# A change to a kernel

A Trainium2 kernel in Tile. Each change is traced through the code before it is run; then its result is given, and at the end why.

## The inputs

From the reference program:

~~~python
D_MODEL = 1024
BATCH = 1
SEQ = 1024
DEPTH = 1
SSM_HEADS = 16
SSM_HEAD_DIM = 64
SSM_WIDTH = SSM_HEADS * SSM_HEAD_DIM
SSM_GROUPS = 2
SSM_STATE = 128
CONV_WIDTH = 4
CHUNK = 128
CONV_DIM = SSM_WIDTH + 2 * SSM_GROUPS * SSM_STATE
ATT_HEADS = 16
ATT_HEAD_DIM = 64
ATT_WIDTH = ATT_HEADS * ATT_HEAD_DIM
Q_BLOCK = 128
MIX_WIDTH = SSM_WIDTH + ATT_WIDTH
D_FF = 4 * D_MODEL
SPLITS = [SSM_WIDTH,
          SSM_WIDTH + CONV_DIM,
          SSM_WIDTH + CONV_DIM + SSM_HEADS,
          SSM_WIDTH + CONV_DIM + SSM_HEADS + ATT_WIDTH,
          SSM_WIDTH + CONV_DIM + SSM_HEADS + 2 * ATT_WIDTH,
          SSM_WIDTH + CONV_DIM + SSM_HEADS + 3 * ATT_WIDTH]
IN_COLS = SPLITS[-1] + ATT_HEADS
DEEPNORM_ALPHA = (2.0 * DEPTH) ** 0.25
DEEPNORM_BETA = (8.0 * DEPTH) ** -0.25
LN_EPS = 1e-5
RMS_EPS = 1e-5
kernel_name = "hymba_ssd_fox_deepnorm_adaln"
_drawn_inputs = setup_inputs
def setup_inputs(seed: int = 0) -> dict:
    key = jax.random.key(seed)
    ks = jax.random.split(key, 24)
    f32 = jnp.float32
    nrm = lambda k, shape, s: jax.random.normal(k, shape, f32) * s
    dt0 = jnp.exp(jax.random.uniform(ks[6], (DEPTH, SSM_HEADS), f32,
                                     np.log(1e-3).astype(np.float32), np.log(1e-1).astype(np.float32)))
    return {
        "x": nrm(ks[0], (BATCH, SEQ, D_MODEL), 1.0),
        "c": nrm(ks[1], (BATCH, D_MODEL), 1.0),
        "w_ada": nrm(ks[2], (DEPTH, D_MODEL, 6 * D_MODEL), 0.5 * D_MODEL ** -0.5),
        "b_ada": nrm(ks[3], (DEPTH, 6 * D_MODEL), 0.01),
        "w_in": nrm(ks[4], (DEPTH, D_MODEL, IN_COLS), D_MODEL ** -0.5),
        "conv_w": nrm(ks[5], (DEPTH, CONV_WIDTH, CONV_DIM), CONV_WIDTH ** -0.5),
        "conv_b": nrm(ks[7], (DEPTH, CONV_DIM), 0.01),
        "dt_bias": dt0 + jnp.log(-jnp.expm1(-dt0)),
        "a_log": jnp.log(jax.random.uniform(ks[8], (DEPTH, SSM_HEADS), f32, 1.0, 16.0)),
        "d_skip": 1.0 + nrm(ks[9], (DEPTH, SSM_HEADS), 0.1),
        "ssm_norm_w": 1.0 + nrm(ks[10], (DEPTH, SSM_WIDTH), 0.05),
        "f_bias": jax.random.uniform(ks[11], (DEPTH, ATT_HEADS), f32, 1.0, 4.0),
        "attn_norm_w": 1.0 + nrm(ks[12], (DEPTH, ATT_WIDTH), 0.05),
        "w_out": nrm(ks[13], (DEPTH, MIX_WIDTH, D_MODEL), DEEPNORM_BETA * MIX_WIDTH ** -0.5),
        "ln1_g": 1.0 + nrm(ks[14], (DEPTH, D_MODEL), 0.05),
        "ln1_b": nrm(ks[15], (DEPTH, D_MODEL), 0.01),
        "w_ff_in": nrm(ks[16], (DEPTH, D_MODEL, D_FF), D_MODEL ** -0.5),
        "w_ff_out": nrm(ks[17], (DEPTH, D_FF, D_MODEL), DEEPNORM_BETA * D_FF ** -0.5),
        "ln2_g": 1.0 + nrm(ks[18], (DEPTH, D_MODEL), 0.05),
        "ln2_b": nrm(ks[19], (DEPTH, D_MODEL), 0.01),
    }
def setup_inputs(seed=0):
    import zlib
    import numpy as np
    out = dict(_drawn_inputs(seed))
    spreads = {}
    factors = {'b_ada': 3.593,
     'conv_b': 8.0,
     'ssm_norm_w': 3.402,
     'attn_norm_w': 3.369,
     'ln1_b': 5.587,
     'ln2_b': 5.694}
    for name, (base, spread) in spreads.items():
        noise = np.random.default_rng([zlib.crc32(name.encode()), seed]).standard_normal(out[name].shape)
        drawn = base * np.exp(spread * noise) if base else spread * noise
        out[name] = __import__('jax').numpy.asarray(drawn.astype(out[name].dtype))
    for name, factor in factors.items():
        out[name] = (out[name] * factor).astype(out[name].dtype)
    return out
~~~

## The kernel

This version passes the check below.

~~~python
from contextlib import ExitStack, contextmanager
import concourse.bass as bass
import concourse.tile as tile
from concourse import mybir
from concourse.masks import make_identity
from concourse._compat import with_exitstack
F32 = mybir.dt.float32
F32R = mybir.dt.float32r
BF16 = mybir.dt.bfloat16
AF = mybir.ActivationFunctionType
ALU = mybir.AluOpType
PSUM = bass.MemoryType.PSUM
DRAM = bass.MemoryType.DRAM
P = 128
D = 1024
T = 1024
KT = D // P
TB = T // P
NH = 16
NPAIR = 8
NF = 32
ALPHA = 2.0 ** 0.25
LN_EPS = 1e-5
RMS_EPS = 1e-5
NEG = -1.0e30
TAPS = None
@with_exitstack
def layer_kernel(ctx, tc, x, xT, c, w_ada, b_ada_t, b_ada, w_in, w_dtf, conv_w, conv_b, dtf_bias,
                 a_log, d_skip, norm_w, w_out, ln1_t, ln_rows, w1, w2, out):
    nc = tc.nc
    def tap(name, t):
        if TAPS is not None and name in TAPS:
            shape = list(t.shape)
            o = nc.dram_tensor(f"tap_{name}", shape, F32, kind="ExternalOutput").ap()
            nc.sync.dma_start(out=o, in_=t)
    cst = ctx.enter_context(tc.tile_pool(name="cst", bufs=1))
    sb = ctx.enter_context(tc.tile_pool(name="sb", bufs=1))
    sm = ctx.enter_context(tc.tile_pool(name="sm", bufs=4))
    ps = ctx.enter_context(tc.tile_pool(name="ps", bufs=1, space=PSUM))
    dr = ctx.enter_context(tc.tile_pool(name="dr", bufs=1, space=DRAM))
    SLOTS = {"hx": 8, "qk": 8, "v": 4, "w": 3, "raw": 2, "P": 5, "pt": 4, "cum": 2, "misc": 3}
    def T4(tag, name, dt=F32, shape=(P, 1024)):
        return sb.tile(list(shape), dt, name=name, tag=tag, bufs=SLOTS[tag])
    def R4(tag, name, shape=(P, 1024)):
        return T4(tag, name, F32R, shape)
    PB = {"mm": 1, "S": 2, "t": 2, "o": 1}
    def PT(tag, name, shape=(P, 512), dt=F32):
        return ps.tile(list(shape), dt, name=name, tag=tag, bufs=PB[tag])
    def mm(o, l, r, start, stop):
        nc.tensor.matmul(o, l, r, start=start, stop=stop)
    def load(o, i):
        return nc.sync.dma_start(out=o, in_=i)
    store = load
    @contextmanager
    def after(ins):
        with tc.issue_after(ins.ins):
            yield
    def split(raw, hi, lo, hi_eng="pool", scale=None, lo_eng="dve"):
        if scale is None:
            if hi_eng == "pool":
                nc.gpsimd.tensor_scalar(hi, raw, 1.0, 1.0, op0=ALU.mult, op1=ALU.mult)
            elif hi_eng == "act":
                nc.scalar.copy(hi, raw)
            else:
                nc.vector.tensor_copy(hi, raw)
            eng = nc.vector if lo_eng == "dve" else nc.gpsimd
            eng.tensor_tensor(lo, raw, hi.bitcast(F32), op=ALU.subtract)
        else:
            nc.scalar.activation(hi, raw, AF.Copy, scale=scale)
            nc.vector.scalar_tensor_tensor(lo, raw, scale, hi.bitcast(F32), op0=ALU.mult, op1=ALU.subtract)
    identf = cst.tile([P, P], F32, name="identf")
    make_identity(nc, identf)
    identb = cst.tile([P, P], BF16, name="identb")
    nc.vector.tensor_copy(identb, identf)
    ones = cst.tile([P, P], F32, name="ones")
    nc.vector.memset(ones, 1.0)
    tri = cst.tile([P, P], F32, name="tri")
    nc.gpsimd.affine_select(tri, ones, pattern=[[1, P]], compare_op=ALU.is_ge, fill=0.0, base=0,
                            channel_multiplier=-1)
    maskf = cst.tile([P, P], F32, name="maskf")
    nc.vector.memset(maskf, 0.0)
    nc.gpsimd.affine_select(maskf, maskf, pattern=[[-1, P]], compare_op=ALU.is_ge, fill=NEG, base=0,
                            channel_multiplier=1)
    maskb = cst.tile([P, P], BF16, name="maskb")
    nc.vector.tensor_copy(maskb, maskf)
    mhalf = cst.tile([P, 8], F32, name="mhalf")
    nc.vector.memset(mhalf, -0.5)
    sgn = cst.tile([P, 32], F32, name="sgn")
    nc.vector.memset(sgn[:, :16], 1.0)
    nc.vector.memset(sgn[:, 16:], -1.0)
    c_sb = cst.tile([P, KT], F32, name="c_sb")
    load(c_sb, c)
    c_act = cst.tile([P, KT], F32, name="c_act")
    nc.scalar.activation(c_act, c_sb, AF.Silu)
    b_t = cst.tile([P, 48], F32, name="b_t")
    load(b_t, b_ada_t)
    SH1, SC1, G1, SH2, SC2, G2 = range(6)
    mod_t = cst.tile([P, 6, KT], F32, name="mod_t")
    def ada_sum(sec, j, tag, name):
        raw = T4(tag, "raw_ada", shape=(P, KT, P))
        load(raw, w_ada[sec * 8 + j])
        nc.gpsimd.tensor_tensor(raw, raw, c_act.unsqueeze(2).broadcast_to([P, KT, P]), op=ALU.mult)
        red = sb.tile([P, P], F32, name="ada_red", tag="q2", bufs=4)
        nc.vector.tensor_reduce(red, raw.rearrange("p k c -> p c k"), axis=mybir.AxisListType.X, op=ALU.add)
        return red
    hT = []
    ADA_TAGS = ["P"] * 5 + ["pt"] * 4 + ["cum"] * 2 + ["P"] * 5
    def h_tile(j):
        pst = PT("t", "ada_ps", (P, 2))
        mm(pst[:, 0:1], ada_sum(SC1, j, ADA_TAGS[2 * j], "r"), ones[:, 0:1], True, True)
        mm(pst[:, 1:2], ada_sum(SH1, j, ADA_TAGS[2 * j + 1], "r"), ones[:, 0:1], True, True)
        nc.vector.scalar_tensor_tensor(mod_t[:, SC1, j:j + 1], pst[:, 0:1], 1.0, b_t[:, 8 + j:9 + j],
                                       op0=ALU.add, op1=ALU.add)
        nc.vector.tensor_tensor(mod_t[:, SH1, j:j + 1], pst[:, 1:2], b_t[:, j:j + 1], op=ALU.add)
        xt = T4("v", "xt")
        load(xt, xT[j * P:(j + 1) * P, :])
        nc.scalar.activation(xt, xt, AF.Identity, scale=mod_t[:, SC1, j:j + 1], bias=mod_t[:, SH1, j:j + 1])
        t = sb.tile([P, 2, T], F32R, name="h_hl", tag="hx", bufs=SLOTS["hx"])
        split(xt, t[:, 0, :], t[:, 1, :], "act")
        hT.append((t[:, 0, :], t[:, 1, :]))
    g_rows = {}
    gsum = {}
    def ada_rest(sec, j):
        red = ada_sum(sec, j, "raw", "r")
        yield
        pst = PT("mm", "adar_ps", (P, P))
        if sec in (G1, G2):
            mm(pst, ones, red, True, True)
            if j == 0:
                gsum[sec] = dr.tile([P, 1024], F32, name=f"grow{sec}")
            g = sb.tile([P, P], F32, name="ada_g", tag="q2", bufs=4)
            nc.vector.tensor_copy(g, pst)
            load(gsum[sec][:, j * P:(j + 1) * P], g)
        else:
            mm(pst[:, 0:1], red, ones[:, 0:1], True, True)
            nc.vector.tensor_tensor(mod_t[:, sec, j:j + 1], pst[:, 0:1], b_t[:, sec * 8 + j:sec * 8 + j + 1], op=ALU.add)
    rest = [(s, j) for s in (SC2, SH2, G2, G1) for j in range(8)]
    pend = []
    def ada_some(n):
        for g in pend:
            next(g, None)
        pend.clear()
        for _ in range(min(n, len(rest))):
            g = ada_rest(*rest.pop(0))
            next(g)
            pend.append(g)
    def w_prep(src, hi_eng="pool", tag="w"):
        raw = T4("raw", "raw_w", shape=(P, KT, P))
        ld = load(raw, src)
        w = []
        for kh in range(2):
            t = R4(tag, "w_hl", (P, 2, 4, P))
            split(raw[:, kh * 4:kh * 4 + 4, :], t[:, 0], t[:, 1], hi_eng)
            w.append(t)
        return w, ld
    def wk_(w, k):
        return w[k // 4][:, 0, k % 4, :], w[k // 4][:, 1, k % 4, :]
    def proj(w, half, M=P, o=None, tag="mm", ks=range(KT)):
        if o is None:
            o = PT(tag, "mm_ps")
        ts = slice(half * 512, half * 512 + 512)
        for k in ks:
            whi, wlo = wk_(w, k)
            mm(o[:M], whi, hT[k][0][:, ts], k == 0, False)
            mm(o[:M], whi, hT[k][1][:, ts], False, False)
            mm(o[:M], wlo, hT[k][0][:, ts], False, k == KT - 1)
        return o
    h_tile(0)
    cw = cst.tile([P, 12, 4], F32, name="cw")
    load(cw, conv_w)
    cb_ = cst.tile([P, 12], F32, name="cb_")
    load(cb_, conv_b)
    dsk = cst.tile([P, 8], F32, name="dsk")
    load(dsk, d_skip)
    nw = cst.tile([P, 16], F32, name="nw")
    load(nw, norm_w)
    l1t = cst.tile([P, 16], F32, name="l1t")
    load(l1t, ln1_t)
    dtfb = cst.tile([P, 32], F32, name="dtfb")
    load(dtfb, dtf_bias.partition_broadcast(P))
    alog = cst.tile([P, 16], F32, name="alog")
    load(alog, a_log.partition_broadcast(P))
    dtf_w = T4("misc", "dtf_w", shape=(P, KT, 32))
    load(dtf_w, w_dtf)
    dtf_t = R4("misc", "dtf_hl", (P, 2, KT, 32))
    split(dtf_w, dtf_t[:, 0], dtf_t[:, 1], "dve")
    ZI, XI, QI, KI, VI = 0, 8, 20, 28, 36
    w_first = [w_prep(w_in[XI + 8], "dve")[0]]
    for j in range(1, KT):
        h_tile(j)
    dtf_raw = T4("misc", "dtf_raw")
    for half in range(2):
        o = proj([dtf_t[:, :, 0:4, :], dtf_t[:, :, 4:8, :]], half, 32, tag=("mm", "o")[half])
        nc.vector.tensor_copy(dtf_raw[:32, half * 512:half * 512 + 512], o[:32])
    tp = PT("t", "t_ps", (P, 8, 32))
    for b in range(TB):
        nc.tensor.transpose(tp[:, b, :], dtf_raw[:32, b * P:(b + 1) * P], identf[:32, :32])
    dtn = cst.tile([P, 8, 32], F32, name="dtn")
    nc.vector.tensor_tensor(dtn, tp, dtfb.unsqueeze(1).broadcast_to([P, 8, 32]), op=ALU.add)
    nc.vector.tensor_tensor(dtn, dtn, sgn.unsqueeze(1).broadcast_to([P, 8, 32]), op=ALU.mult)
    wk = T4("misc", "wk", shape=(P, 4, 256))
    u, s_, s2, q_ = (wk[:, i, :] for i in range(4))
    av = dtn.rearrange("p a b -> p (a b)")
    nc.vector.scalar_tensor_tensor(u, av, -1.0, av, op0=ALU.mult, op1=ALU.min)
    nc.scalar.activation(u, u, AF.Exp)
    nc.vector.tensor_scalar(s_, u, 2.0, None, op0=ALU.add)
    nc.vector.reciprocal(s_, s_)
    nc.vector.tensor_tensor(s_, s_, u, op=ALU.mult)
    nc.vector.tensor_tensor(s2, s_, s_, op=ALU.mult)
    nc.vector.tensor_scalar(q_, s2, 1.0 / 15.0, None, op0=ALU.mult)
    for n in (13, 11, 9, 7, 5, 3):
        nc.vector.scalar_tensor_tensor(q_, q_, 1.0 / n, s2, op0=ALU.add, op1=ALU.mult)
    nc.vector.scalar_tensor_tensor(q_, q_, 1.0, s_, op0=ALU.add, op1=ALU.mult)
    nc.vector.tensor_scalar(u, av, 0.0, None, op0=ALU.max)
    nc.vector.scalar_tensor_tensor(av, q_, 2.0, u, op0=ALU.mult, op1=ALU.add)
    an = cst.tile([P, 16], F32, name="an")
    nc.scalar.activation(an, alog, AF.Exp)
    al = cst.tile([P, 8, 32], F32, name="al")
    nc.vector.tensor_scalar(an, an, -1.0, None, op0=ALU.mult)
    nc.vector.tensor_tensor(al[:, :, :16], dtn[:, :, :16], an.unsqueeze(1).broadcast_to([P, 8, 16]), op=ALU.mult)
    nc.vector.tensor_copy(al[:, :, 16:], dtn[:, :, 16:])
    csp = PT("t", "cs_ps", (P, 8, 32))
    mm(csp.rearrange("p a b -> p (a b)"), tri, al.rearrange("p a b -> p (a b)"), True, True)
    ttp = PT("o", "tt_ps", (P, 8, 32))
    mm(ttp.rearrange("p a b -> p (a b)"), ones, al.rearrange("p a b -> p (a b)"), True, True)
    cs = cst.tile([P, 8, 32], F32, name="cs")
    tot = cst.tile([P, 8, 32], F32, name="tot")
    nc.vector.tensor_copy(tot, ttp)
    nc.vector.tensor_copy(cs, csp)
    off = cst.tile([P, 8, 16], F32, name="off")
    nc.vector.tensor_copy(off[:, 0, :], tot[:, 0, 16:])
    for b in range(1, 7):
        nc.vector.tensor_tensor(off[:, b, :], off[:, b - 1, :], tot[:, b, 16:], op=ALU.add)
    nc.vector.tensor_tensor(cs[:, 1:, 16:], cs[:, 1:, 16:], off[:, 0:7, :], op=ALU.add)
    dte = cst.tile([P, 8, 16], F32, name="dte")
    nc.vector.tensor_tensor(dte, tot[:, :, :16], cs[:, :, :16], op=ALU.subtract)
    nc.scalar.activation(dte, dte, AF.Exp)
    etot = cst.tile([P, 8, 16], F32, name="etot")
    nc.scalar.activation(etot, tot[:, :, :16], AF.Exp)
    rows = T4("misc", "rows")
    for hb in range(2):
        rp = PT("t", "r_ps")
        for b in range(4):
            nc.tensor.transpose(rp[:32, b * P:(b + 1) * P], cs[:, hb * 4 + b, :], identf)
        nc.vector.tensor_copy(rows[:32, hb * 512:hb * 512 + 512], rp[:32])
    rowd = dr.tile([32, T], F32, name="rowd")
    load(rowd, rows[:32])
    def conv_tile(i, utag, atag, w=None, pst=None):
        if w is None:
            w, _ = w_prep(w_in[XI + i])
        u = T4(utag, "conv_u")
        a = T4(atag, "conv_a")
        for half in range(2):
            hs = slice(half * 512, half * 512 + 512)
            o = proj(w, half, o=None if pst is None else pst[:, hs], tag=("mm", "o")[half])
            nc.scalar.copy(u[:, hs], o)
            nc.scalar.activation(a[:, hs], o, AF.Identity, bias=cb_[:, i:i + 1], scale=cw[:, i, 3:4])
        for tapi in (2, 1, 0):
            s = 3 - tapi
            nc.vector.scalar_tensor_tensor(a[:, s:], u[:, :T - s], cw[:, i, tapi:tapi + 1], a[:, s:],
                                           op0=ALU.mult, op1=ALU.add)
        nc.scalar.activation(a, a, AF.Silu)
        return a
    def z_tile(i):
        w, _ = w_prep(w_in[ZI + i])
        z = T4("qk", "z_s")
        for half in range(2):
            o = proj(w, half, tag=("mm", "o")[half])
            nc.scalar.activation(z[:, half * 512:half * 512 + 512], o, AF.Silu)
        return z
    persist = ["P", "P", "P", "P", "P", "pt"]
    CT, BN, CBM = [], [], []
    def group_prep(g):
        wb = w_first[0] if g == 0 else None
        bT = conv_tile(8 + g, "qk", "qk", wb, PT("S", "b_ps", (P, 1024)) if g == 0 else None)
        cT = conv_tile(10 + g, "qk", persist[3 * g], None, PT("S", "c_ps", (P, 1024)) if g == 0 else None)
        bn = T4(persist[3 * g + 1], "b_nat", shape=(P, 8, P))
        cbm = T4(persist[3 * g + 2], "cbm", shape=(P, 8, P))
        btp = PT("S", "s2_ps", (P, 8, P))
        for b in range(8):
            nc.tensor.transpose(btp[:, b, :], bT[:, b * P:(b + 1) * P], identf)
        nc.scalar.copy(bn, btp)
        cbp = PT("S", "s2_ps", (P, 8, P))
        for b in range(8):
            mm(cbp[:, b, :], bT[:, b * P:(b + 1) * P], cT[:, b * P:(b + 1) * P], True, True)
        nc.vector.tensor_tensor(cbm, cbp, tri.unsqueeze(1).broadcast_to([P, 8, P]), op=ALU.mult)
        CT.append(cT)
        BN.append(bn)
        CBM.append(cbm)
    yd = dr.tile([16, P, T], F32, name="yd")
    def ssd(p, xs, z):
        g = p // 4
        h0 = 2 * p
        xp = PT("S", "s2_ps", (P, 8, P))
        for b in range(8):
            nc.tensor.transpose(xp[:, b, :], xs[:, b * P:(b + 1) * P], identf)
        xc = T4("qk", "xc", shape=(P, 8, 2, 64))
        xd = T4("qk", "xd", shape=(P, 8, 2, 64))
        nc.vector.tensor_tensor(xc, xp.rearrange("p c (h d) -> p c h d", h=2),
                                dtn[:, :, h0:h0 + 2].unsqueeze(3).broadcast_to([P, 8, 2, 64]), op=ALU.mult)
        nc.gpsimd.tensor_tensor(xd, xc, dte[:, :, h0:h0 + 2].unsqueeze(3).broadcast_to([P, 8, 2, 64]), op=ALU.mult)
        stp = PT("S", "s2_ps", (P, 8, P))
        for b in range(7):
            mm(stp[:, b, :], BN[g][:, b, :], xd[:, b, :, :].rearrange("p h d -> p (h d)"), True, True)
        pv = T4("pt", "prev", shape=(P, 8, P))
        nc.vector.memset(pv[:, 0, :], 0.0)
        for b in range(7):
            for h in range(2):
                hs = slice(h * 64, h * 64 + 64)
                nc.vector.scalar_tensor_tensor(pv[:, b + 1, hs], pv[:, b, hs], etot[:, b, h0 + h:h0 + h + 1],
                                               stp[:, b, hs], op0=ALU.mult, op1=ALU.add)
        ea = T4("misc", "ea")
        for h in range(2):
            load(ea[h * 64:h * 64 + 64, :], rowd[h0 + h:h0 + h + 1, :].broadcast_to([64, T]))
        nc.scalar.activation(ea, ea, AF.Exp)
        ydg = PT("S", "s2_ps", (P, 8, P))
        for h in range(2):
            ar = T4("cum", "arow", shape=(P, 8, P))
            load(ar.rearrange("p c l -> p (c l)"), rowd[h0 + h:h0 + h + 1, :].broadcast_to([P, T]))
            sc = T4("v", "scores", shape=(P, 8, P))
            nc.gpsimd.tensor_tensor(sc, ar, cs[:, :, h0 + h:h0 + h + 1].broadcast_to([P, 8, P]), op=ALU.subtract)
            nc.vector.tensor_scalar(sc, sc, 0.0, None, op0=ALU.min)
            nc.scalar.activation(sc, sc, AF.Exp)
            nc.vector.tensor_tensor(sc, sc, CBM[g], op=ALU.mult)
            for b in range(8):
                mm(ydg[h * 64:h * 64 + 64, b, :], xc[:, b, h, :], sc[:, b, :], True, True)
        yo = PT("S", "s2_ps", (P, 8, P))
        for b in range(8):
            mm(yo[:, b, :], pv[:, b, :], CT[g][:, b * P:(b + 1) * P], True, True)
        nc.vector.tensor_tensor(ea, yo.rearrange("p c d -> p (c d)"), ea, op=ALU.mult)
        nc.vector.tensor_tensor(ea, ydg.rearrange("p c d -> p (c d)"), ea, op=ALU.add)
        nc.vector.scalar_tensor_tensor(ea, xs, dsk[:, p:p + 1], ea, op0=ALU.mult, op1=ALU.add)
        if p == 0:
            tap("ssdy0", ea)
        nc.vector.tensor_tensor(ea, ea, z, op=ALU.mult)
        store(yd[p], ea)
    group_prep(0)
    xz = [(conv_tile(0, "qk", "qk"), z_tile(0))]
    for p in range(NPAIR):
        wn = w_prep(w_in[XI + p + 1])[0] if p + 1 < NPAIR else None
        ssd(p, *xz[p])
        if p + 1 < NPAIR:
            xz.append((conv_tile(p + 1, "qk", "qk", wn), z_tile(p + 1)))
        if p == 1:
            group_prep(1)
        ada_some(2)
    marks = {}
    def qkv(p, st):
        ws = [w_prep(w_in[QI + p])]
        for n, idx, scale in (("q", KI + p, 0.125), ("k", VI + p, 1.0), ("v", None, None)):
            w, _ = ws[-1]
            if idx is not None:
                ws.append(w_prep(w_in[idx]))
                marks["w"] = ws[-1][1]
                st[n] = ts = [R4("qk", f"{n}_st") for _ in range(2)]
            else:
                vT = T4("misc", "vT")
                st["v"] = []
            for half in range(2):
                hs = slice(half * 512, half * 512 + 512)
                o = PT("mm" if p or half else "o", "mm_ps")
                proj(w, half, o=o, ks=range(0, 4))
                yield
                proj(w, half, o=o, ks=range(4, 8))
                if idx is not None:
                    e = sm.tile([P, 512], F32, name="qk_e", tag="o_half", bufs=2)
                    nc.scalar.activation(e, o, AF.Copy, scale=scale)
                    for h in range(2):
                        mine = slice(h * 64, h * 64 + 64)
                        other = slice(64 - h * 64, 128 - h * 64)
                        t = ts[h]
                        nc.gpsimd.tensor_scalar(t[mine, hs], e[mine, :], 1.0, 1.0, op0=ALU.mult, op1=ALU.mult)
                        nc.vector.tensor_tensor(t[other, hs], e[mine, :], t[mine, hs].bitcast(F32), op=ALU.subtract)
                else:
                    nc.scalar.copy(vT[:, hs], o)
                yield
        for half in range(2):
            vt = R4("v", "v_s", (P, 4, 2, P))
            o = PT("t", "t_ps", (P, 4, 2, 64))
            for b in range(4):
                nc.tensor.transpose(o[:, b, :, :].rearrange("p h d -> p (h d)"),
                                    vT[:, (half * 4 + b) * P:(half * 4 + b + 1) * P], identf)
            nc.scalar.copy(vt[:, :, :, 0:64], o)
            nc.vector.tensor_tensor(vt[:, :, :, 64:128], o, vt[:, :, :, 0:64].bitcast(F32), op=ALU.subtract)
            st["v"].append(vt)
            yield
    def probs(st, h, g, cum):
        q1, k = st["q"][h], st["k"][h]
        q2 = st["q2"].pop((h, g))
        out = []
        for i in range(2):
            tb = 2 * g + i
            W = (tb + 1) * P
            if g >= 2:
                sp = PT("S", "s_ps", (P, 1024))
                pt = T4("P", "probs")[:, :W]
            elif i == 0:
                sp2 = PT("S", "s_ps", (P, 1024))
                pt2 = T4("P", "probs")
                sp, pt = sp2, pt2[:, :W]
            else:
                sp, pt = sp2[:, 512:], pt2[:, W - P:2 * W - P]
            for s0 in range(0, W, 512):
                s1 = min(W, s0 + 512)
                last = s1 == W
                mm(sp[:, s0:s1], q1[:, tb * P:(tb + 1) * P], k[:, s0:s1], True, False)
                mm(sp[:, s0:s1], q2[:, i * P:(i + 1) * P], k[:, s0:s1], False, not last)
                if last:
                    mm(sp[:, tb * P:W], identb, maskb, False, True)
            m = sm.tile([P, 4], F32, name="m", tag="m", bufs=6)
            nc.vector.tensor_tensor_reduce(out=pt, in0=sp[:, :W], in1=cum[:, :W], op0=ALU.add,
                                           op1=ALU.max, scale=1.0, scalar=-3.0e38, accum_out=m[:, 0:1])
            nc.vector.tensor_scalar(m[:, 1:2], m[:, 0:1], -1.0, None, op0=ALU.mult)
            nc.scalar.activation(pt, pt, AF.Exp, bias=m[:, 1:2], scale=1.0, accum_out=m[:, 2:3])
            nc.vector.reciprocal(m[:, 3:4], m[:, 2:3])
            nc.gpsimd.tensor_scalar(pt, pt, m[:, 3:4], 1.0, op0=ALU.mult, op1=ALU.mult)
            out.append(pt)
        return out
    def swap(st, h, g):
        q1 = st["q"][h]
        t0 = 2 * g * P
        q2 = sb.tile([P, 256], F32R, name="q2", tag="q2", bufs=4)
        store(q2[0:64, :].bitcast(F32), q1[64:128, t0:t0 + 256].bitcast(F32))
        store(q2[64:128, :].bitcast(F32), q1[0:64, t0:t0 + 256].bitcast(F32))
        st.setdefault("q2", {})[h, g] = q2
    def weigh(st, h, g, pts, og):
        for cc in range(g + 1):
            last = cc == g
            n = 384 if last else 512
            tp = PT("t", "t_ps")
            blocks = [(0, 0, 0), (0, 1, 128)] + ([(1, 1, 256)] if last else [(1, 0, 256), (1, 1, 384)])
            for sbi, ti, at in blocks:
                s = 2 * cc + sbi
                nc.tensor.transpose(tp[:, at:at + P], pts[ti][:, s * P:(s + 1) * P], identf)
            hl = R4("pt", "pt_hl", (P, 2, 512))
            nc.scalar.copy(hl[:, 0, :n], tp[:, :n])
            nc.vector.tensor_tensor(hl[:, 1, :n], tp[:, :n], hl[:, 0, :n].bitcast(F32), op=ALU.subtract)
            for sbi in range(2):
                s = 2 * cc + sbi
                lv = st["v"][s // 4][:, s % 4, h, :]
                for e in range(2):
                    if last and sbi == 1:
                        mm(og[:, 128:256], lv, hl[:, e, 256:384], False, e == 1)
                    else:
                        mm(og, lv, hl[:, e, sbi * 256:sbi * 256 + 256], cc == 0 and sbi == 0 and e == 0, False)
    def finish(p, g, o, yT):
        gs = slice(g * 256, g * 256 + 256)
        for h in range(2):
            mine = slice(h * 64, h * 64 + 64)
            other = slice(64 - h * 64, 128 - h * 64)
            ot = sm.tile([P, 256], F32, name="o_half", tag="o_2", bufs=2)
            nc.scalar.copy(ot[mine, :], o[other, h, :])
            nc.vector.tensor_tensor(yT[mine, gs], o[mine, h, :], ot[mine, :], op=ALU.add)
        if g == 3:
            if p == 0:
                tap("yatt0", yT)
            ld = store(yd[8 + p], yT)
            if p == NPAIR - 1:
                marks["last"] = ld
    def mod_row(sec, tag, name):
        g = T4(tag, name)
        bb = T4("v", "b_row")
        load(g, gsum[sec])
        load(bb, b_ada[sec * 1024:(sec + 1) * 1024].unsqueeze(0).broadcast_to([P, 1024]))
        nc.vector.scalar_tensor_tensor(g, g, 1.0, bb, op0=ALU.add, op1=ALU.add)
        return g
    def row(i, tag, name):
        r = T4(tag, name) if tag != "hx" else sb.tile([P, 1024], F32, name=name, tag="hx", bufs=SLOTS["hx"])
        load(r, ln_rows[i:i + 1, :].broadcast_to([P, 1024]))
        return r
    def wout_prep(k, tag):
        raw = T4("raw", "raw_o")
        load(raw, w_out[k * P:(k + 1) * P, :])
        if tag == "hx":
            t = sb.tile([P, 2, 1024], F32R, name="wo_hl", tag="hx", bufs=SLOTS["hx"])
            hi, lo = t[:, 0, :], t[:, 1, :]
        else:
            hi = R4(tag, "wo_hi")
            lo = R4(tag, "wo_lo")
        if k % 2:
            nc.gpsimd.tensor_scalar(raw, raw, nw[:, k:k + 1], 1.0, op0=ALU.mult, op1=ALU.mult)
            split(raw, hi, lo, "act", lo_eng="pool")
        else:
            split(raw, hi, lo, scale=nw[:, k:k + 1])
        return hi, lo
    def y_block(part, tb, rtag):
        raw = T4(rtag, "y_raw", shape=(P, KT, P))
        with after(marks["last"] if "last" in marks else marks["w"]):
            marks["y", part, tb] = load(raw, yd[part * 8:part * 8 + 8, :, tb * P:(tb + 1) * P].rearrange("k p t -> p k t"))
        parts = []
        for kh in range(2):
            t = R4("w" if "last" not in marks else "P", "y_hl", (P, 2, 4, P))
            split(raw[:, kh * 4:kh * 4 + 4, :], t[:, 0], t[:, 1], "act", lo_eng="pool" if part else "dve")
            parts.append(t)
        nc.scalar.activation(raw, raw, AF.Square)
        red = sb.tile([P, P], F32, name="sq_red", tag="q2", bufs=4)
        nc.vector.tensor_reduce(red, raw.rearrange("p k t -> p t k"), axis=mybir.AxisListType.X, op=ALU.add)
        return [parts, red]
    def y_rms(y):
        o = PT("S" if "last" in marks else "t", "rms_ps", (P, 2))
        mm(o[:, 0:1], y[1], ones[:, 0:1], True, True)
        r = sm.tile([P, 2], F32, name="r_rms", tag="r_rms", bufs=4)
        nc.vector.tensor_scalar(r[:, 0:1], o[:, 0:1], 1.0 / 1024.0, RMS_EPS, op0=ALU.mult, op1=ALU.add)
        nc.gpsimd.tensor_tensor(r[:, 1:2], r[:, 0:1], mhalf[:, 0:1], op=ALU.pow)
        y[1] = r[:, 1:2]
    def out_mm(o, y, wo, half, ks):
        ds = slice(half * 512, half * 512 + 512)
        for k in ks:
            yhi, ylo = y[0][k // 4][:, 0, k % 4, :], y[0][k // 4][:, 1, k % 4, :]
            mm(o, yhi, wo[k][0][:, ds], k == 0, False)
            mm(o, yhi, wo[k][1][:, ds], False, False)
            mm(o, ylo, wo[k][0][:, ds], False, k == KT - 1)
    u0d = dr.tile([TB, P, D], F32, name="u0d")
    def out_ssm(part1):
        with after(marks["w"]):
            wo = [wout_prep(k, "hx") for k in range(KT)]
        y = y_block(0, 0, "raw")
        y_rms(y)
        g1row = mod_row(G1, "v", "g1row")
        part1["g1row"] = g1row
        for tb in range(TB):
            u = T4("misc", "u0")
            nxt = None
            for half in range(2):
                ds = slice(half * 512, half * 512 + 512)
                if half == 0:
                    late = "last" in marks
                o = PT(("mm", "o", "t", "t")[(2 * tb + half) % 4] if late else "mm", "mm_ps")
                out_mm(o, y, wo, half, range(0, 4))
                yield
                if half == 0:
                    load(u, x[tb * P:(tb + 1) * P, :])
                    nxt = y_block(0, tb + 1, "raw") if tb + 1 < TB else None
                out_mm(o, y, wo, half, range(4, 8))
                if half == 1 and nxt is not None:
                    y_rms(nxt)
                e = sm.tile([P, 512], F32, name="o_e", tag="o_half", bufs=2)
                nc.vector.scalar_tensor_tensor(e, o, y[1], g1row[:, ds], op0=ALU.mult, op1=ALU.mult)
                nc.vector.scalar_tensor_tensor(u[:, ds], u[:, ds], ALPHA, e, op0=ALU.mult, op1=ALU.add)
                yield
            store(u0d[tb], u)
            y = nxt
            if tb == 3:
                tags = ["qk"] * 4 + ["pt"] * 2 + ["v", "w"]
                with after(marks["y", 0, 4]):
                    part1["wo"] = [wout_prep(8 + k, tags[k]) for k in range(KT)]
    PIECES = {p: (1, 1, 2, 3) for p in range(NPAIR)}
    PIECES[6] = (2, 2, 2, 1)
    PIECES[7] = (0, 1, 3, 4)
    part1 = {}
    sts = [dict() for _ in range(NPAIR)]
    for _ in qkv(0, sts[0]):
        pass
    units = [(p, g, h) for p in range(NPAIR) for g in range(4) for h in range(2)]
    cums = {}
    ys = {}
    def start(unit):
        p, g, h = unit
        if g == 0 and h == 0:
            for hh in range(2):
                cum = T4("cum", "cumrow")
                marks["cum"] = load(cum, rowd[16 + 2 * p + hh:17 + 2 * p + hh, :].broadcast_to([P, T]))
                cums[hh] = cum
            ys[p] = T4("misc", "y_attT")
        return probs(sts[p], h, g, cums[h])
    swap(sts[0], 0, 0)
    swap(sts[0], 1, 0)
    pts = start(units[0])
    fill = None
    ops = None
    for n, (p, g, h) in enumerate(units):
        if g == 0 and h == 0:
            fill = qkv(p + 1, sts[p + 1]) if p + 1 < NPAIR else out_ssm(part1)
        if g == 3 and h == 1 and p + 1 < NPAIR:
            for _ in fill:
                pass
        if n + 2 < len(units):
            p2, g2, h2_ = units[n + 2]
            swap(sts[p2], h2_, g2)
        nxt = start(units[n + 1]) if n + 1 < len(units) else None
        for _ in range(PIECES[p][g]):
            next(fill, None)
        if h == 0:
            ops = PT("o", "o_ps", (P, 2, 256))
        weigh(sts[p], h, g, pts, ops[:, h, :])
        if h == 1:
            finish(p, g, ops, ys[p])
            if g in (1, 3) or p == 7:
                ada_some(2 if p == 6 else 1)
        pts = nxt
    g2t = cst.tile([P, 8], F32, name="g2t")
    b2t = cst.tile([P, 8], F32, name="b2t")
    nc.vector.scalar_tensor_tensor(g2t, mod_t[:, SC2, :], 1.0, l1t[:, 0:8], op0=ALU.add, op1=ALU.mult)
    nc.vector.scalar_tensor_tensor(b2t, mod_t[:, SC2, :], 1.0, l1t[:, 8:16], op0=ALU.add, op1=ALU.mult)
    nc.vector.tensor_tensor(b2t, b2t, mod_t[:, SH2, :], op=ALU.add)
    def norm(u, o=None, act=False):
        st = sm.tile([P, 2, 6], F32, name="bn", tag="bn", bufs=2)
        mv = sm.tile([P, 4], F32, name="mv", tag="mv", bufs=2)
        for i in range(2):
            ds = slice(i * 512, i * 512 + 512)
            if o is not None:
                nc.vector.tensor_tensor(u[:, ds], u[:, ds], o[:, ds], op=ALU.add)
            nc.vector.bn_stats(st[:, i, :], u[:, ds])
        nc.vector.bn_aggr(mv[:, 0:2], st)
        nc.vector.tensor_scalar(mv[:, 2:3], mv[:, 1:2], LN_EPS, None, op0=ALU.add)
        nc.gpsimd.tensor_tensor(mv[:, 3:4], mv[:, 2:3], mhalf[:, 0:1], op=ALU.pow)
        if act:
            nc.vector.scalar_tensor_tensor(mv[:, 2:3], mv[:, 0:1], -1.0, mv[:, 3:4], op0=ALU.mult, op1=ALU.mult)
            nc.scalar.activation(u, u, AF.Identity, bias=mv[:, 2:3], scale=mv[:, 3:4])
        else:
            nc.vector.tensor_scalar(u, u, mv[:, 0:1], mv[:, 3:4], op0=ALU.subtract, op1=ALU.mult)
    for _ in fill:
        pass
    wo = part1["wo"]
    g1row = part1["g1row"]
    x2d = dr.tile([TB, P, D], F32, name="x2d")
    h2 = [[[sb.tile([P, 4, 512], F32R, name="h2_hl", tag="hx", bufs=SLOTS["hx"]) for _ in range(2)]
           for _ in range(2)] for _ in range(2)]
    def to_h2(tb, u):
        ts = slice(tb % 4 * P, (tb % 4 + 1) * P)
        for hb in range(2):
            tp = PT("S", "t_ps")
            ht = sm.tile([P, 4, P], F32, name="h2_t", tag="o_half", bufs=2)
            for b in range(4):
                k = hb * 4 + b
                nc.tensor.transpose(tp[:, b * P:(b + 1) * P], u[:, k * P:(k + 1) * P], identf)
            for b in range(4):
                k = hb * 4 + b
                nc.scalar.activation(ht[:, b, :], tp[:, b * P:(b + 1) * P], AF.Identity, bias=b2t[:, k:k + 1],
                                     scale=g2t[:, k:k + 1])
            hi, lo = h2[tb // 4][hb]
            split(ht, hi[:, :, ts], lo[:, :, ts], "act")
        store(x2d[tb], u)
    y = y_block(1, 0, "cum")
    y_rms(y)
    before = None
    for tb in range(TB):
        ynext = y_block(1, tb + 1, "cum") if tb + 1 < TB else None
        u = T4("misc", "u1")
        load(u, u0d[tb])
        for half in range(2):
            ds = slice(half * 512, half * 512 + 512)
            o = PT(("mm", "o", "t", "t")[(2 * tb + half) % 4], "mm_ps")
            out_mm(o, y, wo, half, range(KT))
            if half == 1 and ynext is not None:
                y_rms(ynext)
            e = sm.tile([P, 512], F32, name="o_e", tag="o_half", bufs=2)
            nc.vector.scalar_tensor_tensor(e, o, y[1], g1row[:, ds], op0=ALU.mult, op1=ALU.mult)
            nc.vector.tensor_tensor(u[:, ds], u[:, ds], e, op=ALU.add)
        norm(u)
        if before is not None:
            to_h2(*before)
        before = (tb, u)
        y = ynext
    to_h2(*before)
    acctags = ["pt"] * 4 + ["P"] * 3 + ["cum"]
    acc = [None] * TB
    with after(marks["y", 1, 7]):
        g2row = mod_row(G2, "cum", "g2row")
    def ff1(f):
        with after(marks["y", 1, 7]):
            w, _ = w_prep(w1[f], tag=("w", "P")[f % 2])
        ahi = R4("qk", "a_hi")
        alo = R4("qk", "a_lo")
        for half in range(2):
            hs = slice(half * 512, half * 512 + 512)
            o = PT(("mm", "t", "o", "t")[(2 * f + half) % 4], "mm_ps")
            for k in range(KT):
                xhi, xlo = (t[:, k % 4, :] for t in h2[half][k // 4])
                whi, wlo = wk_(w, k)
                mm(o, whi, xhi, k == 0, False)
                mm(o, whi, xlo, False, False)
                mm(o, wlo, xhi, False, k == KT - 1)
            r = sm.tile([P, 512], F32, name="ffr", tag="o_half", bufs=2)
            nc.scalar.activation(r, o, AF.Relu)
            nc.gpsimd.tensor_tensor(r, r, r, op=ALU.mult)
            nc.scalar.copy(ahi[:, hs], r)
            nc.vector.tensor_tensor(alo[:, hs], r, ahi[:, hs].bitcast(F32), op=ALU.subtract)
        return ahi, alo
    def w2_prep(f, tag):
        raw = T4("raw", "raw_w2")
        with after(marks["y", 1, 7]):
            load(raw, w2[f * P:(f + 1) * P, :])
        nc.gpsimd.tensor_tensor(raw, raw, g2row, op=ALU.mult)
        hi = R4(tag, "w2_hi")
        lo = R4(tag, "w2_lo")
        split(raw, hi, lo, "act")
        return hi, lo
    groups = [2] * 14 + [4]
    f = 0
    for gi, gf in enumerate(groups):
        final = gi == len(groups) - 1
        a = []
        w = []
        for i in range(gf):
            a.append(ff1(f))
            w.append(w2_prep(f, "v" if i < 2 else "misc" if i == 2 else "w"))
            f += 1
        if final:
            with after(marks["y", 1, 7]):
                ln2g = row(2, "hx", "ln2g")
                ln2b = row(3, "hx", "ln2b")
        for tb in range(TB):
            ts = slice(tb * P, (tb + 1) * P)
            o = PT("S", "s_ps", (P, 1024))
            for half in range(2):
                ds = slice(half * 512, half * 512 + 512)
                for i in range(gf):
                    mm(o[:, ds], a[i][0][:, ts], w[i][0][:, ds], i == 0, False)
                    mm(o[:, ds], a[i][0][:, ts], w[i][1][:, ds], False, False)
                    mm(o[:, ds], a[i][1][:, ts], w[i][0][:, ds], False, i == gf - 1)
            u = acc[tb]
            if gi == 1 and tb == 0:
                with after(marks["y", 1, 7]):
                    ln1g = row(0, "misc", "ln1g")
                    ln1b = row(1, "misc", "ln1b")
                nc.gpsimd.tensor_scalar(ln1g, ln1g, ALPHA, 1.0, op0=ALU.mult, op1=ALU.mult)
                nc.gpsimd.tensor_scalar(ln1b, ln1b, ALPHA, 1.0, op0=ALU.mult, op1=ALU.mult)
            if gi == tb + 1:
                x2 = T4("misc", "x2")
                load(x2, x2d[tb])
                nc.gpsimd.tensor_tensor(x2, x2, ln1g, op=ALU.mult)
                nc.gpsimd.tensor_tensor(x2, x2, ln1b, op=ALU.add)
                nc.gpsimd.tensor_tensor(u, u, x2, op=ALU.add)
            if gi == 0:
                u = acc[tb] = T4(acctags[tb], "ffacc")
                nc.scalar.copy(u, o)
            elif not final:
                nc.vector.tensor_tensor(u, u, o, op=ALU.add)
            else:
                norm(u, o, act=True)
                for hf, eng in enumerate((nc.gpsimd, nc.vector)):
                    ds = slice(hf * 512, hf * 512 + 512)
                    eng.tensor_tensor(u[:, ds], u[:, ds], ln2g[:, ds], op=ALU.mult)
                    eng.tensor_tensor(u[:, ds], u[:, ds], ln2b[:, ds], op=ALU.add)
                    store(out[ts, ds], u[:, ds])
_OUTS = [((1024, 1024), "float32")]
def prepare(inputs):
    import numpy as np
    n = {k: np.asarray(v) for k, v in inputs.items()}
    cc = np.ascontiguousarray
    def cols(w, first, count):
        return w[:, first:first + count * 128].reshape(8, 128, count, 128).transpose(2, 1, 0, 3)
    x = n["x"][0]
    w_in = n["w_in"][0]
    zc, xb, dtc, qc = 0, 1024, 2560, 2576
    fc = qc + 3 * 1024
    order = np.concatenate([cols(w_in, zc, 8), cols(w_in, xb, 12), cols(w_in, qc, 24)], axis=0)
    w_dtf = np.concatenate([w_in[:, dtc:dtc + 16], w_in[:, fc:fc + 16]], axis=1)
    t8 = lambda v: v.reshape(-1, 128).T
    return {
        "x": cc(x),
        "xT": cc(x.T),
        "c": cc(t8(n["c"][0])),
        "w_ada": cc(cols(n["w_ada"][0], 0, 48)),
        "b_ada_t": cc(t8(n["b_ada"][0])),
        "b_ada": cc(n["b_ada"][0]),
        "w_in": cc(order),
        "w_dtf": cc(w_dtf.reshape(8, 128, 32).transpose(1, 0, 2)),
        "conv_w": cc(n["conv_w"][0].reshape(4, 12, 128).transpose(2, 1, 0)),
        "conv_b": cc(t8(n["conv_b"][0])),
        "dtf_bias": cc(np.concatenate([n["dt_bias"][0], n["f_bias"][0]])),
        "a_log": cc(n["a_log"][0]),
        "d_skip": cc(t8(np.repeat(n["d_skip"][0], 64))),
        "norm_w": cc(t8(np.concatenate([n["ssm_norm_w"][0], n["attn_norm_w"][0]]))),
        "w_out": cc(n["w_out"][0]),
        "ln1_t": cc(t8(np.concatenate([n["ln1_g"][0], n["ln1_b"][0]]))),
        "ln_rows": cc(np.stack([n["ln1_g"][0], n["ln1_b"][0], n["ln2_g"][0], n["ln2_b"][0]])),
        "w1": cc(cols(n["w_ff_in"][0], 0, 32)),
        "w2": cc(n["w_ff_out"][0]),
    }
def kernel(**inputs):
    import concourse.bacc as bacc
    from concourse.bass_utils import run_bass_kernel_spmd
    nc = bacc.Bacc("TRN2", target_bir_lowering=False, num_devices=1)
    laid = prepare(inputs)
    arrays, args = {}, []
    for name, a in laid.items():
        arrays[f"in_{name}_dram"] = a
        args.append(nc.dram_tensor(f"in_{name}_dram", a.shape, mybir.dt.from_np(a.dtype), kind="ExternalInput").ap())
    for i, (shape, dtype) in enumerate(_OUTS):
        args.append(nc.dram_tensor(f"out_{i}_dram", shape, F32, kind="ExternalOutput").ap())
    with tile.TileContext(nc, schedule_with_timeline_sim=True) as tc:
        layer_kernel(tc, *args)
    r = run_bass_kernel_spmd(nc, [arrays], core_ids=[0])
    return r.results[0]["out_0_dram"].reshape(1, 1024, 1024)
~~~

## The check

Each version is built for the chip and then run in the instruction-level simulator with its race detector on. The run must end, and the outputs must be finite and agree with the reference within bounds. A version can fail by a data race, a semaphore race, a deadlock, NaN or inf, wrong values, a read of memory that it has not written, or a refusal by the build. The simulator fills memory that was never written with NaN and refuses most reads of bytes that still belong to an earlier tile. Tile gives a tile its slot at its first write; tiles of one tag take their slots in the order in which the code first writes them, while other ready work may be reordered; a deadlock over slots is found when the kernel is built.

## Change 1, to the kernel above

~~~diff
--- before.py
+++ after.py
@@ -489,7 +489,7 @@
             marks["y", part, tb] = load(raw, yd[part * 8:part * 8 + 8, :, tb * P:(tb + 1) * P].rearrange("k p t -> p k t"))
         parts = []
         for kh in range(2):
-            t = R4("w" if "last" not in marks else "P", "y_hl", (P, 2, 4, P))
+            t = R4("w" if "last" not in marks or (part, tb, kh) == (1, 0, 1) else "P", "y_hl", (P, 2, 4, P))
             split(raw[:, kh * 4:kh * 4 + 4, :], t[:, 0], t[:, 1], "act", lo_eng="pool" if part else "dve")
             parts.append(t)
         nc.scalar.activation(raw, raw, AF.Square)
@@ -512,9 +512,10 @@
             mm(o, ylo, wo[k][0][:, ds], False, k == KT - 1)
     u0d = dr.tile([TB, P, D], F32, name="u0d")
     def out_ssm(part1):
+        y = y_block(0, 0, "raw")
         with after(marks["w"]):
             wo = [wout_prep(k, "hx") for k in range(KT)]
-        y = y_block(0, 0, "raw")
+        yield
         y_rms(y)
         g1row = mod_row(G1, "v", "g1row")
         part1["g1row"] = g1row
@@ -525,7 +526,7 @@
                 ds = slice(half * 512, half * 512 + 512)
                 if half == 0:
                     late = "last" in marks
-                o = PT(("mm", "o", "t", "t")[(2 * tb + half) % 4] if late else "mm", "mm_ps")
+                o = PT(("t", "t", "mm", "o")[(2 * tb + half) % 4] if late else "mm", "mm_ps")
                 out_mm(o, y, wo, half, range(0, 4))
                 yield
                 if half == 0:
@@ -540,13 +541,18 @@
                 yield
             store(u0d[tb], u)
             y = nxt
-            if tb == 3:
-                tags = ["qk"] * 4 + ["pt"] * 2 + ["v", "w"]
-                with after(marks["y", 0, 4]):
-                    part1["wo"] = [wout_prep(8 + k, tags[k]) for k in range(KT)]
+            tags = ["qk"] * 4 + ["pt"] * 2 + ["v", "w"]
+            if tb == 1:
+                with after(marks["y", 0, 2]):
+                    part1["wo"] = [wout_prep(8 + k, tags[k]) for k in range(2)]
+            if "last" in marks and len(part1["wo"]) == 2:
+                with after(marks["y", 0, tb + 1]):
+                    part1["wo"] += [wout_prep(8 + k, tags[k]) for k in range(2, KT)]
+            if tb == 5:
+                part1["y"] = y_block(1, 0, "cum")
     PIECES = {p: (1, 1, 2, 3) for p in range(NPAIR)}
     PIECES[6] = (2, 2, 2, 1)
-    PIECES[7] = (0, 1, 3, 4)
+    PIECES[7] = (1, 1, 2, 3)
     part1 = {}
     sts = [dict() for _ in range(NPAIR)]
     for _ in qkv(0, sts[0]):
@@ -570,10 +576,13 @@
     ops = None
     for n, (p, g, h) in enumerate(units):
         if g == 0 and h == 0:
-            fill = qkv(p + 1, sts[p + 1]) if p + 1 < NPAIR else out_ssm(part1)
+            fill = qkv(p + 1, sts[p + 1]) if p + 1 < NPAIR else fill
         if g == 3 and h == 1 and p + 1 < NPAIR:
             for _ in fill:
                 pass
+            if p == NPAIR - 2:
+                fill = out_ssm(part1)
+                next(fill)
         if n + 2 < len(units):
             p2, g2, h2_ = units[n + 2]
             swap(sts[p2], h2_, g2)
@@ -586,7 +595,7 @@
         if h == 1:
             finish(p, g, ops, ys[p])
             if g in (1, 3) or p == 7:
-                ada_some(2 if p == 6 else 1)
+                ada_some(2 if p in (5, 6) else 1)
         pts = nxt
     g2t = cst.tile([P, 8], F32, name="g2t")
     b2t = cst.tile([P, 8], F32, name="b2t")
@@ -631,7 +640,7 @@
             hi, lo = h2[tb // 4][hb]
             split(ht, hi[:, :, ts], lo[:, :, ts], "act")
         store(x2d[tb], u)
-    y = y_block(1, 0, "cum")
+    y = part1["y"]
     y_rms(y)
     before = None
     for tb in range(TB):
~~~

### Trace

1. The diff, hunk by hunk.
 - `y_block`: the second half tile of (part 1, tb 0) takes tag "w" (3 slots) instead of "P" (5 slots).
 - `out_ssm` head: `y_block(0, 0, "raw")` moves before the eight `wout_prep(k, "hx")`, and a bare `yield` follows them.
 - PSUM rotation when late: ("t","t","mm","o") replaces ("mm","o","t","t").
 - `part1["wo"]`: two entries are prepared at tb 1, six more once "last" is in `marks`; `y_block(1, 0, "cum")` moves to tb 5.
 - `PIECES[7]` becomes (1,1,2,3); `PIECES[6]` stays (2,2,2,1).
 - Main loop: `out_ssm` is created and advanced once in unit (6,3,1), after `qkv(7)` is drained.
 - `ada_some(2 if p in (5, 6) else 1)`: two more sums are popped during pair 5.
 - After `out_ssm`, `y = part1["y"]`.

2. Tag "hx" at the earlier start. `wout_prep(k, "hx")` takes eight tiles of eight slots, all holding `hT`. The last readers of `hT` are the `proj` calls of `qkv(7)`. `for _ in fill: pass` exhausts that generator before `next(fill)`, so every reader is already traced and the slots can be released. Closed.

3. Tags "w" and "raw" at the earlier start. `y_block(0,0,"raw")` takes one raw slot and two "w" slots; the w tiles of `qkv(7)` are released by matmuls already in the code. The raw tile is freed by the split, Square and the `tensor_reduce` that reads it. `marks["w"]` was set by `qkv(7)`, and "last" is not in `marks`. Closed.

4. What the second `next` runs. In unit (6,3,1), after the first `next(fill)`, the loop `for _ in range(PIECES[p][g])` has count `PIECES[6][3]` = 1. `out_ssm` therefore resumes past the new `yield` in that same unit: `y_rms(y)`, then `g1row = mod_row(G1, "v", "g1row")`, then the first four k of tb 0 half 0. `mod_row` executes `load(g, gsum[sec])`, all 1024 columns. Are all eight column blocks of `gsum[G1]` written by then?

5. The count of ada sections. `rest` holds 32 pairs in the order SC2, SH2, G2, G1. The ssd loop pops 2 per pair for 8 pairs: 16, which is SC2 and SH2. In attention, with h 1 and g 1 or 3:
 - pairs 0 to 4: 1 + 1 each, total 10 (26 popped);
 - unit (5,1,1): 2 (28); unit (5,3,1): 2 (30);
 - unit (6,1,1): 2 (32), namely (G1,6) and (G1,7).

 `ada_some` runs only the first `next` of each popped generator, which stops at `yield` after `red = ada_sum(...)`. The write `load(gsum[sec][:, j * P:(j + 1) * P], g)` is in the second half, which runs at the next `ada_some` through `for g in pend: next(g, None)`.

6. When that next call comes. After (6,1,1) the condition `g in (1, 3) or p == 7` with `h == 1` next holds at (6,3,1). Within that unit the order is: drain, `out_ssm`, swap, `start`, the PIECES loop, `weigh`, `finish`, `ada_some`. The flush that writes columns 768 to 1023 of `gsum[G1]` thus stands after the `mod_row` load of those columns. Does anything else write them? `gsum[sec]` is made by `dr.tile` at j 0 and is written only in `ada_rest`. No other line does.

7. Can reordering rescue it? Dependencies are tracked from access history in code order. The load precedes the two stores, so the edge for columns 768 to 1023 is a write after a read: the stores wait for the load. On every schedule the load reads 256 columns that nothing has written. Columns 0 to 767 are sound, since (G1,4) and (G1,5), popped at (5,3,1), are flushed at (6,1,1).

8. Comparison with the code before. There the pops were 28 through pair 5, 30 at (6,1,1) and 32 at (6,3,1); the flush came at (7,0,1). `out_ssm` first advanced at (7,1,0), because `PIECES[7][0]` was 0. The sums were complete one unit before the read. The change brings the read from (7,1,0) to (6,3,1), while the final flush moves only from (7,0,1) to the end of (6,3,1).

9. Would a build deadlock come earlier? At tb 1 the four "qk" tiles of `wo` fit beside the four of pair 7, as pair 6's are released by (6,3,1). After the first yield, pair 7 gives 2 × (1+1+2+3) = 14 advances plus the one in (6,3,1), so 15: tb 3 is in progress when "last" is set. At its end the other six `wo` entries are made: four more "qk", four "pt", two "v", two "w". Their owners are attention tiles and, in "v", `b_row`, whose readers are traced, and `y_hl` tiles in "w", whose matmuls need none of the new `wo`. No cycle closes.

10. Tags at tb 5. `y_block(1,0,"cum")` puts one tile in "P" and one in "w": w then holds two `wo` and one y, 3 of 3. "P" holds that one tile plus two pairs of part 0, 5 of 5. "last" exists by then, so the read of `yd[8:16]` follows all the stores in the code. Closed.

11. PSUM rotation. "mm" and "o" have one buffer and "t" two; late tiles are each read by the `scalar_tensor_tensor` on `e` before the following use, and `ops` has no uses left once "last" is set. Closed.

12. Weighing. One certain fault: the `gsum[G1]` load of `mod_row` in unit (6,3,1) covers columns 768 to 1023 before their only writers. Those DRAM bytes are the simulator's NaN fill. The first event is the read of memory never written; NaN is its consequence. The build should get through, so the forecast is a failure by an unwritten read, with NaN as the other possible label.

Verdict before the run: it reads memory that it has not written, or goes out of bounds (chance of passing: 4 in 100).

### Result

The version produced NaN or inf.

~~~text
NonfiniteError: grow2_6390 has 32768 nan elements, 25%
~~~

## Trying a fix

Step 6 found this fault: `grow2` is `gsum[G1]`, section 2, and the 32768 nan elements are 128 rows by columns 768 to 1023, 25% of 128 by 1024. The pending second halves must run before `out_ssm` reaches `mod_row`; flushing them there keeps the early start.

~~~diff
--- before.py
+++ after.py
@@ -582,4 +582,5 @@
                 pass
             if p == NPAIR - 2:
+                ada_some(0)
                 fill = out_ssm(part1)
                 next(fill)
~~~

`rest` is empty after (6,1,1), so `ada_some(0)` only finishes (G1,6) and (G1,7), and their stores precede the `mod_row` load in code order. The two `ada_g` tiles enter "q2" earlier, but the sums they replace are freed there too, and "mm" is free once `qkv(7)` is drained. The remaining risk is a later fault that the NaN hid; the first build got through with nearly the same slot order. Chance of passing: 88 in 100.

The patched version passed the check.

The run confirms that `gsum[G1]` is complete before `mod_row` loads it and that no second fault stood behind the NaN; the patched version was not run on a chip. `ada_some(0)` cures the fault and gives up no part of the change, only the later place of the last two flushes. Moving the `mod_row` call behind the first `yield` of tb 0 is another place to mend, not run.

## Why change 1 failed

Tile takes a dependency from the order in which the code writes the accesses, so a load that stands before its only writers has no write to wait for, and the stores wait for the load instead. Before the change the order of the code protected the gate row: the last flush, at (7,0,1), stood before the first advance of `out_ssm`, at (7,1,0), so the load waited for the stores. A chip would read whatever bytes the DRAM tile held into `g1row` (not run), so it is harmed too.

The trace in hindsight. Steps 4 to 7 decided it: the second advance of `out_ssm` in (6,3,1), the two-stage `ada_rest`, and the blocks left unwritten. Step 12 expected an unwritten read with NaN as the other label; the checker reported that read as NaN, so the cause is the right one. Recounted, steps 5 and 8 hold. The failing run reached the simulator, so the build found no slot deadlock, as step 9 said of that version. The patched version keeps the tags and the PSUM rotation, and its pass supports steps 10 and 11 in simulation.

To carry over. When a consumer inside a generator is advanced earlier, count the producer's items up to the stage that stores them, not the stage that begins them, and compare the place of that flush in the code's order with the place of the read. The unit alone is not enough: here both stood in (6,3,1), the read first.
